# A change to a kernel

A Trainium2 kernel in Tile. Each change is traced through the code before it is run; then its result is given, and at the end why.

## The inputs

From the reference program:

~~~python
D_MODEL = 1024
BATCH = 1
SEQ = 128
DEPTH = 1
DEC_BATCH = 1
DEC_SEQ = 512
PAST_LEN = 256
GRID_W = 64
ML_HEADS = 4
ML_HEAD_DIM = D_MODEL // ML_HEADS
ML_WIDTH = ML_HEADS * ML_HEAD_DIM
DA_HEADS = 8
DA_HEAD_DIM = D_MODEL // (2 * DA_HEADS)
DA_V_DIM = 2 * DA_HEAD_DIM
DA_QK_WIDTH = 2 * DA_HEADS * DA_HEAD_DIM
DA_WIDTH = DA_HEADS * DA_V_DIM
D_FF = 2816
N_MOD = 9
N_GATE_COLS = 4 * ML_HEADS
CHUNK = 128
Q_BLOCK = 128
ROPE_BASE = 10000.0
EPS = 1e-6
IN_SIZES = (ML_WIDTH, ML_WIDTH, ML_WIDTH, ML_WIDTH, N_GATE_COLS,
            DA_QK_WIDTH, DA_QK_WIDTH, DA_WIDTH, D_MODEL, D_MODEL)
D_IN = 4 * ML_WIDTH + N_GATE_COLS + 2 * DA_QK_WIDTH + DA_WIDTH + 2 * D_MODEL
kernel_name = 'diffusion_hybrid_mlstm_diffattn_step'
~~~

The reference program's inputs, by name, type and shape:

~~~text
x_prompt: float32 [1, 128, 1024]
x_sample: float32 [1, 512, 1024]
c: float32 [1, 1024]
cache_k: float32 [1, 1, 256, 8, 2, 64]
cache_v: float32 [1, 1, 256, 8, 128]
state_C: float32 [1, 1, 2, 4, 256, 256]
state_n: float32 [1, 1, 2, 4, 256]
state_m: float32 [1, 1, 2, 4]
c_ctx: float32 [1024]
w_ada: float32 [1, 1024, 9216]
b_ada: float32 [1, 9216]
g_norm: float32 [1, 3, 1024]
ffn1_w1: float32 [1, 1024, 2816]
ffn1_w3: float32 [1, 1024, 2816]
ffn1_w2: float32 [1, 2816, 1024]
ffn2_w1: float32 [1, 1024, 2816]
ffn2_w3: float32 [1, 1024, 2816]
ffn2_w2: float32 [1, 2816, 1024]
w_in: float32 [1, 1024, 9232]
b_gate: float32 [1, 16]
g_qn: float32 [1, 64]
g_kn: float32 [1, 64]
lam_q1: float32 [1, 64]
lam_k1: float32 [1, 64]
lam_q2: float32 [1, 64]
lam_k2: float32 [1, 64]
g_sub: float32 [1, 128]
g_mh: float32 [1, 4, 256]
w_br_m: float32 [1, 1024, 1024]
w_br_d: float32 [1, 1024, 1024]
w_out: float32 [1, 1024, 1024]
~~~

## The kernel

This version passes the check below. Parts that the changes do not touch are left out, as marked.

~~~python
from contextlib import ExitStack, contextmanager
import concourse.bass as bass
import concourse.tile as tile
from concourse import mybir
from concourse._compat import with_exitstack
F32 = mybir.dt.float32
F32R = mybir.dt.float32r
BF16 = mybir.dt.bfloat16
AF = mybir.ActivationFunctionType
ALU = mybir.AluOpType
AX = mybir.AxisListType
PSUM = bass.MemoryType.PSUM
DRAM = bass.MemoryType.DRAM
D = 1024
F = 2816
NS = 512
NP = 128
T = NS + NP
HALF = T // 2
KT = D // 128
# ... lines 21 to 26 left out
def tile_trunk(ctx: ExitStack, tc: tile.TileContext, a: dict):
# ... lines 28 to 42 left out
    def act(*args, **kw):
        return placed(nc.scalar.activation(*args, **kw))
# ... lines 45 to 65 left out
    def natural_log_exp():
        tc.keep_in_program_order(nc.scalar.preload_act_table_set("natural_log_exp_and_others"))
    cp = ctx.enter_context(tc.tile_pool(name="const", bufs=1))
    rawp = ctx.enter_context(tc.tile_pool(name="raw", bufs=2))
    wp = ctx.enter_context(tc.tile_pool(name="wring", bufs=2))
    hp = ctx.enter_context(tc.tile_pool(name="hh", bufs=1))
    dp = ctx.enter_context(tc.tile_pool(name="scratch", bufs=1, space=DRAM))
    in_order = [True]
    def dma(out, in_):
        ins = nc.sync.dma_start(out=out, in_=in_)
        if in_order[0]:
            tc.keep_in_program_order(ins)
        return ins
    def load(pool, shape, src, **kw):
        t = pool.tile(shape, F32, **kw)
        dma(t, src)
        return t
    right = ExitStack()
    ntmp = right.enter_context(tc.tile_pool(name="ntmp", bufs=1, side="right"))
    def residual():
        stack = ExitStack()
        pool = stack.enter_context(tc.tile_pool(name="x1", bufs=1, side="right", reuse_waits="tile"))
# ... lines 88 to 108 left out
    def half(hf):
        return slice(hf * HALF, (hf + 1) * HALF)
    def load_raw(src):
        return load(rawp, [128, 2048], src, tag="raw", name="raw")
    def split_into(h, lo, src, raw=None):
        raw = load_raw(src) if raw is None else raw
# ... lines 115 to 117 left out
    def split_w(src, pool=None, tag="w", raw=None):
# ... lines 119 to 126 left out
    class Banks:
        def __init__(self, pool):
            self.pool, self.order = pool, list(range(8))
        def tile(self, shape, dtype, tag, name):
            i = self.order.pop(0)
            self.order.append(i)
            return self.pool.tile(shape, dtype, tag=f"b{i}", name=name)
# ... lines 134 to 137 left out
    def rstd_of(pool, ss, inv_n, shape, tag, bufs=1, ytag=None, ybufs=1):
# ... lines 139 to 174 left out
    def add_residual(x, ps, d, hf, gate):
        c0 = hf * HALF
        for s0, s1, j in SEGS[hf]:
            ins = stt(x[d][:, s0:s1], ps[:, s0 - c0 : s1 - c0], gate[:, d, j : j + 1], x[d][:, s0:s1], ALU.mult, ALU.add)
# ... lines 179 to 183 left out
    FIRST_GROUPS = ((0, 4), (4, 8), (8, FB))
    def acc_tile(psum):
        return psum.tile([128, 512], F32, tag="mm", name="ps_f")[:, :HALF]
    class Granule:
        def __init__(self, nk, fetch):
            self.nk, self.fetch = nk, fetch
        def load(self):
            self.raw = rawp.tile([128, 2048], F32, tag="raw", name="raw")[:, : 512 * self.nk].rearrange("p (k n) -> p k n", n=256)
            return self.fetch(self.raw)
        def two(self, pool, tag, n, bufs):
            return [pool.tile([128, n], F32R, tag=tag + c, name="w" + tag, bufs=bufs)[:, : n // 4 * self.nk] for c in "HL"]
        def parts(self, fp):
            nk, raw = self.nk, self.raw
            lo, hi = raw[:, :, 0:128], raw[:, :, 128:256]
            B, C = self.two(fp, "B", 1024, 2), self.two(fp, "C", 512, 3)
# ... lines 199 to 217 left out
    class Whole(Granule):
        def split(self, fp=None, t=None):
            flat = self.raw.rearrange("p k n -> p (k n)")
            n = 512 * self.nk
            if t is not None:
                pass
            elif fp is None:
                t = [((0, n, h),) for h in self.two(wp, "w", 2048, None)]
            else:
                B, C = ([fp.tile([128, m], F32R, tag=tag + c, name="w" + tag, bufs=b) for c in "HL"] for tag, m, b in (("B", 1024, 2), ("C", 512, 3)))
                t = [((0, 1024, B[i]), (1024, n, C[i])) for i in range(2)]
            for (c0, c1, lw) in t[1]:
                ((h0, h),) = [(p0, p) for p0, p1, p in t[0] if p0 <= c0 and c1 <= p1]
                h = h[:, c0 - h0 : c1 - h0]
                act(h, flat[:, c0:c1], AF.Copy)
                tt(vec, lw, flat[:, c0:c1], h.bitcast(F32), ALU.subtract)
            self.t = t
# ... lines 235 to 239 left out
    class Winograd:
        def operand_sums(self, pair):
# ... lines 242 to 245 left out
            places = {
# ... lines 247 to 283 left out
        def copy_of(self, p, tag, bufs=1):
# ... lines 285 to 287 left out
        def products(self, work, between, then=(), ahead=None, prepared=False, narrow=0):
# ... lines 289 to 294 left out
            if ahead is not None:
                with tc.issue_after(work[0][0].split_at):
                    work[1][0].parts(self.fp)
                with tc.issue_after(work[1][0].parts_at):
                    ahead()
            for i, (gr, A, done, used) in enumerate(work):
# ... lines 301 to 304 left out
                if i + 2 < n:
                    work[i + 2][0].load()
                elif then:
                    then[i + 2 - n].load()
                if not last and (i > 0 or ahead is None):
                    with tc.issue_after(gr.split_at):
                        work[i + 1][0].parts(self.fp)
# ... lines 312 to 316 left out
                act(Y, X, AF.Copy)
# ... lines 318 to 322 left out
                if not last:
                    work[i + 1][0].sums()
                elif then:
                    then[0].split()
# ... lines 327 to 350 left out
        def add(self, p, u):
            t = self.tmp.tile([128, HALF], F32, tag="nrt", name="t")
            tt(vec, t, p, u, ALU.add)
            return t
    class HalfStep(Winograd):
        def __init__(self, n, fp, tmp, psum, w1, w3, w2, summed):
            self.summed = summed
            self.fp, self.tmp, self.psum, self.w1, self.w3, self.w2 = fp, tmp, psum, w1, w3, w2
            hm = [hp.tile([128, 2, 2, 4, HALF], F32R, tag=t, name="hm") for t in ("hH", "hL")]
            self.part = {(0, 0): hm[0][:, 0], (1, 0): hm[0][:, 1], (1, 1): hm[1][:, 0], (0, 1): hm[1][:, 1]}
            self.g_dram = dp.tile([7, 128, 2, FB, HALF], F32, name=f"g_dram{n}")
            self.up = [
                Granule(4, lambda raw, src=src: dma(raw, src)) for b in range(1, FB) for src in (w1[b], w3[b])
# ... lines 364 to 372 left out
        def begin_gated(self, b):
            self.Q, n = (Q, 8) if b in self.summed else (PLAIN_Q, 4)
            self.SO = self.fp.tile([128, 8, HALF], F32, tag="SO", name="SO")[:, :n]
        def silu_tile(self, f, hf):
            return self.tmp.tile([128, HALF], F32, tag=("nsq", "nt")[f], name="s", bufs=2)
        def gate_plain(self, f, hf, p):
            s = self.silu_tile(f, hf)
            self.at_act = act(s, p[0], AF.Silu)
            tt(vec, self.SO[:, self.Q[f, hf]], p[1], s, ALU.mult)
        def store_g(self, SO, b):
            n = 4
            if b in self.summed:
                self.gated_sums(SO)
                n = 7
            for tag, c0, c1 in (("gA", 0, 4), ("gB", 4, 7)):
# ... lines 388 to 394 stand in the diff
        def gated_sums(self, SO):
            tt(vec, SO[:, S1], SO[:, A21], SO[:, A22], ALU.add)
            tt(vec, SO[:, S3], SO[:, A11], SO[:, A21], ALU.subtract)
            tt(vec, SO[:, S2], SO[:, S1], SO[:, A11], ALU.subtract)
            tt(vec, SO[:, S4], SO[:, A12], SO[:, S2], ALU.subtract)
        def up_done(self, b):
            box = {}
            def of_w1(f, hf, p, u):
                box[f, hf] = s = self.silu_tile(f, hf)
                if u is not None:
                    self.at_vec = tt(vec, s, p, u, ALU.add)
                    p = s
                act(s, p, AF.Silu)
            def of_w3(f, hf, p, u):
                if (f, hf) == (0, 0):
                    self.begin_gated(b)
                    box["SO"] = self.SO
                if u is not None:
                    p = self.add(p, u)
                self.at_vec = tt(vec, box["SO"][:, self.Q[f, hf]], p, box.pop((f, hf)), ALU.mult)
                if len(box) == 1:
                    self.store_g(box["SO"], b)
            return of_w1, of_w3
        def fetch_w2(self, b0, b1, j):
            def f(raw):
                n = b1 - b0
                for h in range(2):
                    ins = dma(raw[:, h * n : (h + 1) * n], self.w2[b0:b1, :, h, 256 * j : 256 * j + 256].rearrange("b p n -> p b n"))
                return ins.ins
# ... lines 424 to 429 left out
        def run_first(self, x, gate, final, between, ahead):
            work, up = self.work, self.ops
            down = {q: [Whole(b1 - b0, self.fetch_w2(b0, b1, j)) for j in range(4)] for q, (b0, b1) in enumerate(FIRST_GROUPS) if q != 1}
            at = [
# ... lines 434 to 437 left out
            def fetch(q, i, eng=nc.gpsimd):
                b0, b1 = FIRST_GROUPS[q]
                eng.dma_start(out=at[q][i][:, :, : b1 - b0].bitcast(F32), in_=self.g_dram[i, :, :, b0:b1, :])
            def moving(q, moves):
                return lambda i: fetch(q, moves[i]) if i in moves else None
            work[-1][3] = moving(0, {S1: 0, S2: 1, A12: 3, S3: 2})
            self.products(work, between, down[0][:2], ahead, prepared=True)
            x = x()
            def unit(q, j, f, hf):
# ... lines 447 to 449 left out
                for kh in range(2):
                    op = at[q][PLAIN_Q[kh, hf]]
                    for b in range(n):
                        w = [down[q][j].w(i, n * kh + b, f) for i in range(2)]
                        mm3(p, *w, op[:, 0, b], op[:, 1, b], kh + b == 0, kh == 1 and b == n - 1)
                self.at_vec = add_residual(x, p, 2 * j + f, hf, gate)
            def seven(j):
                def done(f, hf, p, u):
                    if u is not None:
                        p = self.add(p, u)
                    self.at_vec = add_residual(x, p, 2 * j + f, hf, gate)
                b0, b1 = FIRST_GROUPS[1]
                used = moving(2, {A11: 0, A12: 2, S3: 3} if j == 3 else {})
                return [Granule(b1 - b0, self.fetch_w2(b0, b1, j)), lambda i: at[1][i], done, used]
            mid = [seven(j) for j in range(4)]
            for j in range(4):
                loaded = (down[0][j + 2] if j < 2 else mid[j - 2][0]).load()
                if 0 < j:
# ... lines 468 to 474 stand in the diff
                for hf in range(2):
                    between(len(work) + j, hf)
                    for f in range(2):
                        unit(0, j, f, hf)
                    if (j, hf) == (3, 0):
                        fetch(1, A12)
                        fetch(1, S3)
# ... lines 482 to 488 stand in the diff
            self.products(mid, between_seven, down[2][:2], prepared=True)
            for j in range(4):
# ... lines 491 to 497 stand in the diff
                        unit(2, j, f, hf)
                        final(2 * j + f, hf)
            for j in range(1, 4):
                for f in range(2):
                    unit(2, j, f, 1)
                    final(2 * j + f, 1)
        def run(self, x, gate, final, ahead, aside):
# ... lines 505 to 507 left out
            down = [Whole(n, self.fetch_w2(0, n, j)) for j in range(4)]
            up = self.ops
            at = [[up[i] for i in (A11, S1, S2, A12)], [up[i] for i in (S3, S4, A22)], None]
            def fetch(q, i, eng=nc.sync):
                b0, b1 = ((0, n), *GROUPS)[q]
                eng.dma_start(out=at[q][i][:, :, : b1 - b0].bitcast(F32), in_=self.g_dram[i, :, :, b0:b1, :])
            work = self.up_work()
            work[-1][3] = lambda i: {A11: lambda: fetch(0, 0), S1: lambda: fetch(0, 1), S2: lambda: fetch(0, 2), A12: lambda: fetch(0, 3)}.get(i, nothing)()
            def between(i, at):
                if (i, at) == (0, 1):
                    with tc.issue_after(work[1][0].split_at):
                        aside(i, at)
                else:
                    aside(i, at)
            self.products(work, between, down[:2], ahead)
            at[1] += [self.fp.tile([128, 2, 4, HALF], F32R, tag=tag, name="op") for tag in ("gA", "SO")] + at[0][:2]
            x = x()
            def down_done(q, j):
                def done(f, hf, p, u):
# ... lines 527 to 529 left out
                    add_residual(x, p, d, hf, gate)
# ... lines 531 to 535 left out
                return done, used
            last = [
                [Granule(b1 - b0, self.fetch_w2(b0, b1, j)), lambda i, q=q: at[q][i], *down_done(q, j)]
                for q, (b0, b1) in zip((1, 2), GROUPS) for j in range(4)
            ]
            at[2] = at[0][2:] + at[1][:5]
            moves = {A11: S2, S1: A12, S2: S3, A12: A22, S3: S4}
            for j in range(4):
                ahead = down[j + 2] if j < 2 else last[j - 2][0]
                loaded = ahead.load()
                with tc.issue_after(loaded):
                    for i in ((A11, S1), (S2, A12), (S3,), ())[j]:
                        fetch(1, i)
                if j < 3:
                    down[j + 1].split()
                else:
                    last[0][0].parts(self.fp)
                    last[0][0].sums()
                for hf in range(2):
                    for f in range(2):
                        p = acc_tile(self.psum)
                        for kh in range(2):
                            op = at[0][PLAIN_Q[kh, hf]]
                            for b in range(n):
                                w = [down[j].w(i, n * kh + b, f) for i in range(2)]
                                mm3(p, *w, op[:, 0, b], op[:, 1, b], kh + b == 0, kh == 1 and b == n - 1)
                        add_residual(x, p, 2 * j + f, hf, gate)
# ... lines 563 to 565 left out
            def load_last(load=last[3][0].load):
                with tc.issue_after(load()):
# ... lines 568 to 571 left out
    csil_dram = dp.tile([2, D], F32, name="csil_dram")
# ... lines 573 to 575 left out
    class Columns:
        def __init__(self, n):
            self.todo, self.then, self.next, self.left = list(range(n)), {}, [], [8] * (n // 8)
        def place(self, n, csil, load, ahead=2):
            self.n, self.csil, self.load, self.ahead = n, csil, load, ahead
            self.fetch()
# ... lines 582 to 585 left out
        def tile(self, behind=None):
            self.n -= 1
            n, (raw, junk) = self.todo.pop(0), self.next.pop(0)
            ct = 16 + n
            with ExitStack() as st:
                if behind is not None:
                    st.enter_context(tc.issue_after(behind.ins))
                for v in range(2):
                    placed(vec.tensor_tensor_reduce(
                        out=junk, in0=raw, in1=self.csil[:, v, :], op0=ALU.mult, op1=ALU.add, scale=1.0, scalar=0.0,
                        accum_out=mod[:, ct, v : v + 1],
                    ))
            self.fetch()
            m = n // 8
            self.left[m] -= 1
            if self.left[m] == 0:
                j = slice(16 + 8 * m, 24 + 8 * m)
                tt(vec, mod[:, j, :], mod[:, j, :], b_ada[:, j, None].to_broadcast([128, 8, 2]), ALU.add)
                if m in self.then:
                    self.then[m]()
    x_dram = dp.tile([128, KT, T], F32, name="x_dram")
    hh2 = []
    stats = []
    with ExitStack() as ph:
        fp = ph.enter_context(tc.tile_pool(name="ffn1", bufs=1))
        psum = Banks(ph.enter_context(tc.tile_pool(name="ps1", bufs=1, space=PSUM)))
        small = fp.tile([128, 768], F32, tag="gA", name="small")
# ... lines 613 to 617 left out
        natural_log_exp()
        hs = HalfStep(1, fp, ntmp, psum, a["w1a"], a["w3a"], a["w2a"], range(*FIRST_GROUPS[1]))
        class Opening:
# ... lines 621 to 623 left out
            def load(self, k):
                self.raw[k] = load(fp, [128, 2048], a["w_ada_k"][k], tag=("s1", "s2", "s4", "SO")[k % 4], name="raw_a")
# ... lines 626 to 635 left out
            def squares(self, hf, r):
                p, q = (
                    fp.tile([128, 1024], F32R, tag="B" + c, name="sq", bufs=2)[:, : 2 * HALF].bitcast(F32).rearrange("p (d n) -> p d n", d=2)
# ... lines 639 to 683 left out
            def columns(self, k):
# ... lines 685 to 691 left out
            def norm(self, hf, d):
                c0 = hf * HALF
# ... lines 694 to 703 left out
        raws = [rawp.tile([128, 2048], F32, tag="raw", name="raw") for _ in range(2)]
# ... lines 705 to 716 left out
        def step(ps, k, hf, between=None):
# ... lines 718 to 735 left out
        psum.order = [4, 5, 6]
# ... lines 737 to 760 left out
        psum.order = [0, 1, 2, 3, 4, 5, 6, 7]
        first = acc()
        psum.order = [4, 5, 6]
        for k in range(KT):
            def ahead(k=k):
                if k + 1 < KT:
                    start.columns(k + 1)
# ... lines 768 to 773 left out
                elif k % 2 == 0 and k + 2 < KT:
# ... lines 775 to 796 left out
        hs.work = hs.up_work()
        gated = [hs.work.pop(0)[2] for _ in range(2)]
# ... lines 799 to 802 left out
        psum.order = [4, 5, 6, 7, 0, 1, 2, 3]
        second = acc()
        w1 = [fp.tile([128, n], F32R, tag=tag, name="w" + tag, bufs=bufs) for tag, n, bufs in (("gA", 2048, 1), ("gB", 2048, 1))]
        for k in range(KT):
# ... lines 807 to 811 left out
            if k == 5:
                whole[0].split(t=[((0, 2048, w1[0]),), ((0, 2048, w1[1]),)])
# ... lines 814 to 817 left out
        end, at_act = start.at_vec, hs.at_act
# ... lines 819 to 821 left out
        def whole_units(w, gate, order):
            for f, hf in order:
# ... lines 824 to 826 left out
                gate(f, hf, p, None)
        whole_units(whole[0], gated[0], ((0, 1), (1, 1), (0, 0), (1, 0)))
        with tc.issue_after(end.ins), tc.issue_after(at_act.ins):
            third, fourth = hs.operand_sums(lambda r: x_all[:, 2 * r : 2 * r + 2, :])
        whole[1].split()
        hs.up[3].load()
        hs.store_g(hs.SO, 0)
        whole_units(whole[1], gated[1], ((0, 0), (1, 0), (0, 1), (1, 1)))
        with tc.issue_after(end.ins), tc.issue_after(at_act.ins):
            hs.work[0][0].parts(fp)
            hs.work[0][0].sums()
        columns = Columns(56)
        columns.then = {
# ... lines 840 to 842 left out
        def load_columns(src):
            raw = ada_p[0].tile([128, D], F32, tag="raw", name="raw_a", bufs=2)
            nc.gpsimd.dma_start(out=raw, in_=src)
            return raw, ada_p[1]
        ada = ExitStack()
        ada_p = []
        def begin_columns():
            with tc.issue_after(hs.work[1][0].split_at):
                fourth()
            x_stack.close()
            pool = ada.enter_context(tc.tile_pool(name="ada", bufs=1, side="right", reuse_waits="tile"))
            csil = pool.tile([128, 2, D], F32, name="csil")
            dma(csil, a["c_rows"].partition_broadcast(128))
# ... lines 856 to 871 stand in the diff
                    ada.close()
                    box["x"] = residual()
                    for hf in range(2):
# ... lines 875 to 892 stand in the diff
        def to_mixing(d, hf):
            if not stats:
                stats.extend(Stats(box["l"], h, ntmp) for h in range(2))
            stats[hf].add(d)
            if d % 2:
                dma(x_dram[:, d - 1 : d + 1, half(hf)], box["x"][1][:, d - 1 : d + 1, half(hf)])
            if (d, hf) == (2, 1):
                hh2.extend(hh_tiles(hp))
                norm2(psum, 0)
        def norm2(psum, hf):
            rs = stats[hf].rstd(psum)
            xa, (hH, hL), shift = box["x"][1], hh2, m_of(3)
            for g in range(4):
                xs = xa[:, 2 * g : 2 * g + 2, half(hf)]
                tt(vec, xs, xs, rs[:, None, :].to_broadcast([128, 2, HALF]), ALU.mult)
# ... lines 908 to 915 left out
                ins = tt(vec, hL[:, 2 * g : 2 * g + 2, half(hf)], xs, hH[:, 2 * g : 2 * g + 2, half(hf)].bitcast(F32), ALU.subtract)
            return ins.ins
        class Now:
            def __getitem__(self, d):
                return box["l"][d]
        x = Now()
        hs.run_first(resid, half_m[:, 0], to_mixing, lambda i, at: modulation(i + 2, at), third)
    x_stack = box["x"][0]
# ... lines 924 to 941 left out
    def feat_unit(psum, w, mt, hf, evac, z=None):
        cs = half(hf)
        p = psum.tile([128, 512], F32, tag="mm", name="ps_p")
        p = p[:, :HALF]
# ... lines 946 to 953 left out
    class Fill:
# ... lines 955 to 959 left out
        def granule(self, src, units):
            self.q.append([src, units, None, None])
        def high(self, i):
            if i < len(self.q) and self.q[i][2] is None:
# ... lines 964 to 966 left out
                act(h, raw, AF.Copy)
                self.lows.append(lambda: tt(vec, lo, raw, h.bitcast(F32), ALU.subtract))
                return True
        def low(self):
            if self.lows:
                self.lows.pop(0)()
# ... lines 973 to 1004 left out
        def slot(self, least=1, weight=1.0):
# ... lines 1006 to 1014 left out
    def feat_units(psum, evac, z=None):
# ... lines 1016 to 1036 left out
    psum = att.enter_context(tc.tile_pool(name="ps2", bufs=5, space=PSUM))
# ... lines 1038 to 1040 left out
        raw = load(rawp, [128, KT, 128], a["w_g"], tag="raw", name="wg_raw")
# ... lines 1042 to 1056 left out
        for hf in range(2):
# ... lines 1058 to 1338 left out
    def load_columns_raw(src):
        t = rawp.tile([128, 2048], F32, tag="raw", name="raw_a")
# ... lines 1341 to 1359 left out
    def token(project):
        src, make = project
# ... lines 1362 to 1406 left out
    class Gates(Winograd):
# ... lines 1408 to 1414 left out
        def place_of_fourth(self):
            return self.fp.tile([128, 2, 4, HALF], F32R, tag="s6", name="S")
# ... lines 1417 to 1444 left out
    tok_group(psum, [(w_q, i, e_q) for i in (2, 3, 4)], lambda k: None)
# ... lines 1446 to 1451 left out
    tok_group(psum, [(w_k, i, e_k) for i in (2, 3, 4)], lambda k: None)
    for k in range(KT):
        for hf in range(2):
            gate_step(hf, k)
    G.work[1][0].load()
    def tables():
# ... lines 1458 to 1476 left out
        for nm, g in (("q", g_q), ("k", g_k)):
            A = qk.tile([128, 4, 64], F32, name="ropeA" + nm)
            B = qk.tile([128, 4, 64], F32, name="ropeB" + nm)
# ... lines 1480 to 1485 left out
    rope_p[0] = early.enter_context(tc.tile_pool(name="early", bufs=1, side="right", reuse_waits="tile"))
# ... lines 1487 to 1494 left out
    G.products(G.work, between, narrow=2)
# ... lines 1496 to 1498 left out
    ap = att.enter_context(tc.tile_pool(name="att", bufs=1, reuse_waits="tile"))
# ... lines 1500 to 1514 left out
    def aside(hd, qi, part):
        if hd == 0:
            for _ in range(ROWS.get((qi, part), 0)):
                next(rows, None)
        if part == 0:
            with written():
                fill.low()
        if part == 1 and hd == 1 and qi in (1, 2):
            gate_load(qi - 1)
        if part == 0 and hd == 1 and qi in (2, 3):
            gate_cols()
# ... lines 1526 to 1533 left out
    for hd in range(8):
# ... lines 1535 to 1565 left out
        if hd < 7:
            N = heads[hd + 1]
# ... lines 1568 to 1598 left out
    ada = ExitStack()
    ada_p = ada.enter_context(tc.tile_pool(name="ada2", bufs=1, side="right"))
    mp = ml.enter_context(tc.tile_pool(name="ml", bufs=1, reuse_waits="tile"))
    psum = ml.enter_context(tc.tile_pool(name="ps3", bufs=8, space=PSUM, reuse_waits="tile"))
    mask = load(mp, [128, 2, 128], a["mask"], name="mask")
    fill.pace(1.4, 1)
    class Memory:
        def __init__(self, h):
            self.h = h
        def load(self, fetch=nc.sync.dma_start):
            h = self.h
            self.P = mp.tile([128, 5, 2, 128], F32, tag="P", name="P", bufs=2)
            self.va = mp.tile([128, 5, 258], F32, tag="va", name="va", bufs=2)
            for d in range(2):
                fetch(
                    out=self.P[:, :, d, :], in_=nm_dram[32 * d + h].partition_broadcast(128).rearrange("p (c t) -> p c t", c=5)
                )
            fetch(out=self.va[:, :, 0:256], in_=v_dram[h])
            vec.memset(self.va[:, :, 256:257], 1.0)
            vec.memset(self.va[:, :, 257:258], 0.0)
            for d in range(2):
                tt(vec, self.P[:, :, d, :], self.P[:, :, d, :], mask[:, d, None, :].to_broadcast([128, 5, 128]), ALU.add)
            self.ktok = mp.tile([128, 5, 256], F32, tag="ktok", name="mktok", bufs=2)
            self.hs = mp.tile([128, 5, 256], F32, tag="hs", name="hs", bufs=2)
# ... lines 1623 to 1639 left out
        def cell(self, i, d, accumulate, inter, update):
# ... lines 1641 to 1648 left out
            if inter:
# ... lines 1650 to 1653 left out
                num = mp.tile([128, 258], F32, tag="num", name="num", bufs=3)
                act(num, p2, AF.Copy, scale=cols[:, i, 2, hd : hd + 1])
                tt(vec, num, p1, num, ALU.add)
            if update:
                wv_ = mp.tile([128, 258], F32, tag="wv", name="wv", bufs=2)
                act(wv_, va[:, i, :], AF.Copy, scale=cols[:, i, 1, hd : hd + 1])
                if inter:
                    new = mp.tile([128, 2, 258], F32, tag=f"C{d}", name="C", bufs=2)
                else:
                    new = mp.tile([128, 2, 258], F32, tag="N", name="Cn", bufs=1)
                for dt in range(2):
# ... lines 1665 to 1669 left out
                    else:
                        act(new[:, dt, :], p3, AF.Copy)
# ... lines 1672 to 1675 left out
            den = mp.tile([128, 1], F32, tag="den", name="den", bufs=4)
            ts(den, num[:, 256:257], cols[:, i, 3, hd : hd + 1], ALU.max)
            stt(den, num[:, 256:257], -1.0, den, ALU.mult, ALU.max)
            self.at_vec = vec.reciprocal(den, den)
            if accumulate:
                stt(hs[:, i, :], num[:, 0:256], den, hs[:, i, :], ALU.mult, ALU.add)
            else:
                act(hs[:, i, :], num[:, 0:256], AF.Copy, scale=den)
        def gate(self):
            h = self.h
            self.so = load(mp, [128, 2, T], o_dram[:, 2 * h : 2 * h + 2, :], tag="so", name="so")
            act(self.so, self.so, AF.Ln, bias=1.0)
            act(self.so, self.so, AF.Exp, scale=-1.0)
            self.g = load(mp, [128, 256], a["g_mh"][h].partition_broadcast(128), tag="g_mh", name="g_mh")
        def stats(self):
            ss = mp.tile([128, 5], F32, tag="hss", name="hss")
            for i in range(5):
                junk = mp.tile([128, 256], F32, tag="hjunk", name="hjunk")
                act(junk, self.hs[:, i, :], AF.Square, accum_out=ss[:, i : i + 1])
            self.rs = rstd_of(mp, ss, 1.0 / 256, [128, 5], "hs")
        def finish(self, i):
            hs, so = self.hs, self.so
# ... lines 1698 to 1702 left out
            tt(vec, so[:, :, tok], p[:, 0:256].rearrange("p (a b) -> p a b", a=2), so[:, :, tok], ALU.mult)
            if self.h == 3:
                for dt in range(2):
                    z = zHL[6 + dt]
                    act(z[0][:, tok], so[:, dt, tok], AF.Copy)
                    tt(vec, z[1][:, tok], so[:, dt, tok], z[0][:, tok].bitcast(F32), ALU.subtract)
            elif i == 4:
                nc.sync.dma_start(out=zT_dram[:, 2 * self.h : 2 * self.h + 2, :], in_=so)
    def split_part(src, dst):
        act(dst[:, 0], src, AF.Copy)
        tt(vec, dst[:, 1], src, dst[:, 0].bitcast(F32), ALU.subtract)
        return dst[:, 0], dst[:, 1]
    aHL = []
    def attended():
        k = len(aHL)
        if k % 3 == 0:
            attended.raw = load(rawp, [128, min(3, KT - k), T], aT_dram[:, k : min(k + 3, KT), :], tag="raw", name="a_raw")
        if k < 4:
            t = in_pools["k"].tile([128, 2, T], F32R, tag=f"k{k}", name="aHL")
        else:
            tag = ("ktok", "P", "va", "hs")[k - 4]
            t = mp.tile([128, 2, T], F32R, tag=tag, name="aHL", bufs=2)
        aHL.append(split_part(attended.raw[:, k % 3], t))
    mem = [Memory(h) for h in range(4)]
    in_order[0] = True
    mem[0].load(dma)
    mem[0].load_c()
# ... lines 1730 to 1736 stand in the diff
        mem[0].prep(i)
        fill.slot(0, 0.5)
    for h in range(4):
        m = mem[h]
        later = [[] for _ in range(10)]
        if h < 3:
            mem[h + 1].load()
# ... lines 1744 to 1748 left out
        if h == 3:
            for k in range(KT):
                later[2 + k].append(attended)
        later[9].append(m.gate)
        steps = [(s, 0, s >= 2, True, s < 3) if d == 0 else (3 - s, 1, s >= 2, True, s < 3) for s in range(4) for d in range(2)]
        steps += [(4, d, d == 1, False, True) for d in range(2)]
        for n, (st, then) in enumerate(zip(steps, later)):
            if st[0] == 4 and st[1] == 0 and h < 3:
                mem[h + 1].load_c()
            m.cell(*st)
            if n in ((3, 6, 8), (1, 3, 6, 8), (1, 4, 7), ())[h]:
                columns.tile(m.at_vec)
            for f in then:
                f()
            fill.slot(0)
        m.stats()
    fill.drain()
    y1 = pairs("q", "y1")
    zH, zL = hh_tiles(hp)
    zHL = [(zH[:, k], zL[:, k]) for k in range(KT)]
    sig = [None]
    def gate_of(src, g, mt, hf, **kw):
        if (mt, hf) == (0, 0):
            sig[0] = load(shape=[128, 2, T], src=src[:, 2 * g : 2 * g + 2, :], name="sig", **kw)
            act(sig[0], sig[0], AF.Sigmoid)
        return sig[0][:, mt, half(hf)]
    def d_evac(g):
        def f(p, mt, hf):
            t = gate_of(gd_dram, g, mt, hf, pool=mp, tag=("ktok", "P", "va", "hs")[g], bufs=2)
            tt(vec, y1[g][:, mt, half(hf)], p, t, ALU.mult)
        return f
    for g in range(4):
        fill.granule(a["w_brd"][g], feat_units(psum, d_evac(g), aHL))
    for i in range(5):
        fill.one()
        mem[3].finish(i)
    for k in range(6):
        if k % 3 == 0:
# ... lines 1787 to 1792 stand in the diff
            columns.tile()
    ml.close()
    mix.close()
    psum = Banks(ctx.enter_context(tc.tile_pool(name="ps4", bufs=1, space=PSUM)))
    tmp = ctx.enter_context(tc.tile_pool(name="tmp", bufs=1))
    out = ExitStack()
    zp = out.enter_context(tc.tile_pool(name="yy", bufs=1))
    x_pairs = [pair("k", i, "x") for i in range(2)]
    def load_columns_pair(src):
        raw = pair("k", 2, "raw_a").rearrange("p a t -> p (a t)")[:, :D]
        nc.gpsimd.dma_start(out=raw, in_=src)
        return raw, junk
    junk = pair("k", 3, "junk").rearrange("p a t -> p (a t)")[:, :D]
    columns.place(6, csil2, load_columns_pair, 1)
    with tc.tile_pool(name="gate", bufs=1) as gp:
        yH, yL = hh_tiles(zp)
        yHL = [(yH[:, k], yL[:, k]) for k in range(KT)]
        def m_evac(g):
            def f(p, mt, hf):
                cs = half(hf)
                t = gp.tile([128, HALF], F32, tag="ym", name="ym", bufs=3)
                tt(vec, t, p, gate_of(gm_dram, g, mt, hf, pool=gp, tag="sig", bufs=2), ALU.mult)
                tt(vec, t, t, y1[g][:, mt, cs], ALU.add)
                d = 2 * g + mt
                act(yH[:, d, cs], t, AF.Copy)
                tt(vec, yL[:, d, cs], t, yH[:, d, cs].bitcast(F32), ALU.subtract)
# ... lines 1819 to 1821 left out
        for g in range(2):
            nc.sync.dma_start(out=x_pairs[g], in_=x_dram[:, 2 * g : 2 * g + 2, :])
        while fill.q:
            fill.units(2)
            if columns.n:
                columns.tile()
                if not columns.n:
                    x_pairs += [pair("k", i, "x") for i in range(2, 4)]
                    for g in range(2, 4):
                        nc.sync.dma_start(out=x_pairs[g], in_=x_dram[:, 2 * g : 2 * g + 2, :])
    ada.close()
    x = [x_pairs[d // 2][:, d % 2, :] for d in range(KT)]
    fp = out.enter_context(tc.tile_pool(name="out", bufs=1))
# ... lines 1835 to 1842 left out
    W.append(split_w(a["w_out"][2], fp, "w2"))
    raw = load_raw(a["w_out"][3])
    t = [in_pools["q"].tile([128, 1024], F32R, tag=f"q{i}", name="wo") for i in range(4)]
    for i in range(2):
        r = raw[:, i * 1024 : (i + 1) * 1024]
        act(t[i], r, AF.Copy)
# ... lines 1849 to 1851 left out
    hs = HalfStep(2, None, tmp, psum, a["w1b"], a["w3b"], a["w2b"], range(GROUPS[0][0], FB))
    st = [Stats(x, hf, tmp) for hf in range(2)]
    x2_dram = dp.tile([128, KT, T], F32, name="x2_dram")
    def out_units(hf):
        def evac(p, mt, hf):
            d = 2 * g + mt
            add_residual(x, p, d, hf, m5)
            nc.sync.dma_start(out=x2_dram[:, d, half(hf)], in_=x[d][:, half(hf)])
# ... lines 1860 to 1865 left out
    def normed(hf):
        if hf == 0:
            natural_log_exp()
        rs = st[hf].rstd(psum)
        c0 = hf * HALF
        shift = m_of(6)
        for g in range(4):
            xs = x_pairs[g][:, :, half(hf)]
            tt(vec, xs, xs, rs[:, None, :].to_broadcast([128, 2, HALF]), ALU.mult)
            for d in (2 * g, 2 * g + 1):
                for s0, s1, j in SEGS[hf]:
                    xd, sc, sh = x[d][:, s0:s1], scale[:, 2, d, j : j + 1], shift[:, d, j : j + 1]
                    act(hs.hh(d, hf)[0][:, s0 - c0 : s1 - c0], xd, AF.Identity, scale=sc, bias=sh)
# ... lines 1879 to 1884 left out
    for hf in range(2):
        out_units(hf)
    W = [split_w(src) for src in (a["w1b"][0], a["w3b"][0])]
    out.close()
    queries_of.close()
    hs.fp = ctx.enter_context(tc.tile_pool(name="ffn2", bufs=1, reuse_waits="tile"))
# ... lines 1891 to 1905 left out
                hs.plain(ps[f, i], W[i], f, 1, k)
    for f in range(2):
        hs.gate_plain(f, 1, (ps[f, 0], ps[f, 1]))
    third, fourth = hs.operand_sums(lambda r: x_pairs[r])
    SO = hs.SO
    places = []
    def load_columns_pair(src):
        raw = pair("k", 2, "raw_a").rearrange("p a t -> p (a t)")[:, :D]
        nc.gpsimd.dma_start(out=raw, in_=src)
        return raw, places[2]
    def aside(i, at):
        if (i, at) == (0, 1):
            fourth()
            hs.store_g(SO, 0)
        elif (i, at) == (1, 1):
            places.extend(pair("k", j, n).rearrange("p a t -> p (a t)")[:, :D] for j, n in ((0, "csil"), (1, "csil"), (3, "junk")))
# ... lines 1922 to 1930 stand in the diff
    def residual_pairs():
        x[:] = [x_pairs[d // 2][:, d % 2, :] for d in range(KT)]
        return x
    hs.run(
        residual_pairs, half_m[:, 1], lambda d, hf: nc.sync.dma_start(out=a["y"][:, d, half(hf)], in_=x[d][:, half(hf)]),
        third, aside,
    )
_OUTS = {
    "y": (128, 8, 640), "new_k": (128, 1024), "new_v": (128, 1024),
    "new_c": (2, 4, 128, 2, 258), "new_m": (2, 4, 1),
}
def lay_out(inputs):
# ... lines 1943 to 1946 left out
    def cols(w):
        return w.reshape(8, 128, w.shape[1] // 256, 256).transpose(2, 1, 0, 3)
    def rows(w):
        return w.reshape(w.shape[0] // 256, 2, 128, 1024).transpose(0, 2, 1, 3)
    x = np.concatenate([i["x_sample"][0], i["x_prompt"][0]], 0)
    o["x"] = x.T.reshape(8, 128, 640).transpose(1, 0, 2)
# ... lines 1953 to 1961 left out
    o["b_ada"] = i["b_ada"][0].reshape(72, 128).T
# ... lines 1963 to 1965 left out
    o["w_ada_c"] = wa[:, 2048:].T.reshape(28, 2, 128, 1024).transpose(0, 2, 1, 3)
# ... lines 1967 to 1971 left out
    at = 0
    for n, width in (("mq", 1024), ("mk", 1024), ("mv", 1024), ("mo", 1024), ("g", 16), ("dq", 1024), ("dk", 1024), ("dv", 1024), ("gm", 1024), ("gd", 1024)):
        s = w[:, at : at + width]
        at += width
# ... lines 1976 to 2049 left out
~~~

## The check

Each version is built for the chip and then run in the instruction-level simulator with its race detector on. The run must end, and the outputs must be finite and agree with the reference within bounds. A version can fail by a data race, a semaphore race, a deadlock, NaN or inf, wrong values, a read of memory that it has not written, or a refusal by the build. The simulator fills memory that was never written with NaN and refuses most reads of bytes that still belong to an earlier tile. Tile gives a tile its slot at its first write; tiles of one tag take their slots in the order in which the code first writes them, while other ready work may be reordered; a deadlock over slots is found when the kernel is built.

## Change 1, to the kernel above

~~~diff
--- before.py
+++ after.py
@@ -388,7 +388,7 @@
                 if c0 < n:
                     g = self.fp.tile([128, 2048 if c0 else 2560], F32R, tag=tag, name="g")
                     g = g[:, : 2 * (c1 - c0) * HALF].rearrange("p (v s n) -> p v s n", v=2, s=c1 - c0)
-                    act(g[:, 0], SO[:, c0:c1], AF.Copy)
+                    self.at_act = act(g[:, 0], SO[:, c0:c1], AF.Copy)
                     tt(vec, g[:, 1], SO[:, c0:c1], g[:, 0].bitcast(F32), ALU.subtract)
                     for i in range(2):
                         nc.sync.dma_start(out=self.g_dram[c0:c1, :, i, b, :].rearrange("s p n -> p s n"), in_=g[:, i].bitcast(F32))
@@ -468,7 +468,8 @@
                     with tc.issue_after(loaded):
                         fetch(1, (A11, S1, S2)[j - 1], nc.sync)
                 if j < 3:
-                    down[0][j + 1].split()
+                    with tc.issue_after(self.at_act.ins):
+                        down[0][j + 1].split()
                 else:
                     mid[0][0].parts(self.fp)
                     mid[0][0].sums()
@@ -482,7 +483,7 @@
             fetch(1, A22)
             fetch(1, S4)
             def between_seven(i, hf):
-                if (i, hf) == (2, 0):
+                if (i, hf) == (3, 0):
                     at[2][1] = self.fp.tile([128, 2, 3, HALF], F32R, tag="gA", name="op")
                     fetch(2, 1)
                 between(len(work) + 4 + i, hf)
@@ -491,7 +492,8 @@
                 if j < 2:
                     down[2][j + 2].load()
                 if j < 3:
-                    down[2][j + 1].split(self.fp if j < 2 else None)
+                    with tc.issue_after(self.at_vec.ins):
+                        down[2][j + 1].split(self.fp if j < 2 else None)
                 for hf in range(1 if j else 2):
                     between(len(work) + 8 + j, hf)
                     for f in range(2):
@@ -856,16 +858,16 @@
             act(csil, csil, AF.Silu)
             nc.sync.dma_start(out=csil_dram, in_=csil[0:1])
             ada_p.extend((pool, pool.tile([128, D], BF16, name="junk")))
-            columns.place(11, csil, load_columns)
+            columns.place(10, csil, load_columns)
         box = {}
         places = []
         def modulation(i, at):
             if i < 20:
                 if (i, at) == (2, 1):
                     begin_columns()
-                if at and (3 <= i < 18 and not (6 <= i < 14 and i % 2)):
+                if (i, at) == (16, 0) or at and i in (3, 4, 5, 7, 9, 11, 14, 15, 16):
                     columns.tile(hs.at_vec)
-                elif at and i == 18:
+                elif at and i == 17:
                     csil = fp.tile([128, 2, D], F32, tag="gB", name="csil")
                     places.append(csil)
                     dma(csil, csil_dram.partition_broadcast(128))
@@ -875,18 +877,19 @@
                         dma(box["x"][1][:, :, half(hf)], a["x"][:, :, half(hf)])
             elif at or i < 24:
                 if (i, at) == (20, 0):
-                    natural_log_exp()
+                    with tc.issue_after(hs.at_act.ins):
+                        natural_log_exp()
                     g = fp.tile([128, 2 * 4 * HALF], F32, tag="SO", name="ada")
-                    raws = [g[:, i * D : (i + 1) * D] for i in range(2)]
+                    raws = [t[:, i * D : (i + 1) * D] for t in (g, fp.tile([128, 2 * 4 * HALF], F32, tag="gA", name="ada")) for i in range(2)]
                     junk = g[:, 2 * D :].bitcast(BF16)
                     def load_columns(src):
                         raws.append(raws.pop(0))
                         nc.gpsimd.dma_start(out=raws[0], in_=src)
                         return raws[0], junk
-                    columns.place(13, places[0], load_columns)
+                    columns.place(14, places[0], load_columns, 4)
                 for _ in range(TILES.get((i, at), 0)):
                     columns.tile(hs.at_vec)
-        TILES = {(20, 1): 1, (21, 0): 1, (21, 1): 2, (22, 0): 1, (22, 1): 2, (23, 0): 1, (23, 1): 1, (24, 1): 1, (25, 1): 1, (26, 1): 1, (28, 1): 1}
+        TILES = {(20, 1): 1, (21, 0): 1, (21, 1): 2, (22, 0): 1, (22, 1): 2, (23, 0): 2, (23, 1): 1, (24, 1): 1, (25, 1): 1, (26, 1): 1, (26, 0): 1}
         def resid():
             box["l"] = [box["x"][1][:, d, :] for d in range(KT)]
             return box["l"]
@@ -1730,7 +1733,7 @@
     csil2 = ada_p.tile([128, 2, D], F32, name="csil")
     dma(csil2, csil_dram.partition_broadcast(128))
     in_order[0] = False
-    columns.place(18, csil2, load_columns_raw, 1)
+    columns.place(10, csil2, load_columns_raw, 1)
     with written():
         fill.units(2)
     for i in range(5):
@@ -1787,6 +1790,12 @@
             raw = load(rawp, [128, 3, T], zT_dram[:, k : k + 3, :], tag="raw", name="z_raw")
         act(zH[:, k], raw[:, k % 3], AF.Copy)
         tt(vec, zL[:, k], raw[:, k % 3], zH[:, k].bitcast(F32), ALU.subtract)
+    def load_columns_so(src):
+        t = mp.tile([128, 2, T], F32, tag="so", name="raw_a").rearrange("p a t -> p (a t)")[:, :D]
+        nc.gpsimd.dma_start(out=t, in_=src)
+        return t, junk
+    junk = mp.tile([128, 2, 258], F32, tag="N", name="junk", bufs=1).rearrange("p a n -> p (a n)")[:, : D // 2].bitcast(BF16)
+    columns.place(8, csil2, load_columns_so, 1)
     while fill.q:
         fill.one()
         if columns.n:
@@ -1922,9 +1931,9 @@
             for v in range(2):
                 nc.sync.dma_start(out=places[v], in_=csil_dram[v].partition_broadcast(128))
             columns.place(8, Two(places[:2]), load_columns_pair, 1)
-        elif at and 3 <= i < 3 + 15 and i % 2 == 1:
+        elif (i, at) == (16, 0) or at and 3 <= i < 16 and i % 2 == 1:
             columns.tile(hs.at_vec)
-        elif (i, at) == (18, 1):
+        elif (i, at) == (17, 1):
             x_pairs[:] = pairs("k", "x")
             for g in range(4):
                 nc.sync.dma_start(out=x_pairs[g], in_=x2_dram[:, 2 * g : 2 * g + 2, :])
~~~

### Trace

1. The hunks, in order.
   - `store_g`: `self.at_act` now names the last ACT split copy into the `gA`/`gB` tiles.
   - `run_first`, first down loop: the splits `down[0][1..3]` (wring tiles) are traced inside `issue_after(self.at_act.ins)`.
   - `between_seven`: the new `gA` tile `at[2][1]` and `fetch(2, 1)` move from (2, 0) to (3, 0).
   - Last down loop: the splits `down[2][1..3]` go behind `self.at_vec.ins`.
   - `modulation`: first batch 11 to 10 columns; csil in `gB` and the residual pool move from i == 18 to 17; the second batch grows from 13 to 14 columns with four raw places, two in `SO` and two in `gA`, four ahead; `TILES` is rewritten.
   - Memory phase: `columns.place(18...)` becomes `place(10...)`.
   - After zH: a new batch of 8 in tag `so`, with junk in tag `N`.
   - Second half step: column trips and the trip for reloading x move.

2. `at_act`. The old `gate_plain` already sets `self.at_act`, and `at_act.ins` is read in passing code, so the attribute and its type exist before any new use. `store_g` traces its ACT copies inside `self.products(work, ...)`, before the down loop. An edge from a later split to an earlier instruction of the same engine points backward in program order. The split's ACT copies gain the edge; its vector subtractions do not. No cycle arises here.

3. `at_vec` in the last loop. `self.at_vec = add_residual(...)` is set by the `seven` done callbacks and by `unit`. At j = 0 it is the last mid product, at j = 1 and 2 the last unit traced. Each edge again points backward. Closed.

4. Trip numbers of `modulation`. `F` = 2816 with 256-wide blocks gives FB = 11. `hs.up` holds w1 and w3 for b = 1..10, 20 granules. Two entries are popped into `gated`, and `hs.up[3].load()` precedes use of `hs.work[1]`, so `len(work)` is 18. The lambda adds 2: products give i = 2..19, the first down loop 20..23, mid 24..27, the last loop 28..31.

5. First batch. `(i, at) == (16, 0) or at and i in (3, 4, 5, 7, 9, 11, 14, 15, 16)` gives 1 + 9 = 10 tiles, equal to `place(10, ...)`. The last is (16, 1), before `ada.close()` at (17, 1). `gB` was last needed by `store_g` of summed block b = 7, whose w3 is work index 11, that is i = 13. The csil tile at i = 17 follows it. `box["x"]` is set before `x = x()`. Closed.

6. Second batch, places and sizes. `g` and the new `gA` tile are 2·4·320 = 2560 floats each, the width that `store_g` already gives `gA`. Two 1024-float raws fit in each; `g[:, 2048:]` leaves 512 floats, 1024 bf16 of junk. The rotation `raws.append(raws.pop(0))` starting from [g0, g1, A0, A1] places loads 1, 2, 3, 4 in g1, A0, A1, g0. Load 14 is therefore in A0, the first half of the `gA` tile.

7. Second batch, count. The new `TILES` values sum to 1+1+2+1+2+2+1+1+1+1+1 = 14, which matches `place(14, ...)` as a table. Is each key reached? The guard in front of them is unchanged: `elif at or i < 24:`. For (23, 0), i < 24 holds. For (24, 1), (25, 1) and (26, 1), `at` is 1. For the new key (26, 0), `at` is 0 and 26 < 24 is false, so the branch is skipped. The old keys at i >= 24 all had at = 1: (24,1), (25,1), (26,1), (28,1). Only 13 tiles are taken. This stays open and is followed.

8. State after the batch: 10 + 13 = 23 columns done, `self.n` = 1, and `self.next` still holds the pair for column 14 of the batch, because four are fetched ahead; its raw is A0 in `gA` and its junk lies in `SO`. `Columns.fetch` itself is left out, but `place(14, ..., 4)` with four raw places shows loading ahead, and `tile` pops `self.next` before it fetches, so one pair must already be loaded when n is 1.

9. Who reads that pair? `columns.place(10, csil2, load_columns_raw, 1)` sets n, csil and load and does not clear `next`. The first `columns.tile(m.at_vec)` of the memory phase does `self.next.pop(0)` and traces a vector read of A0 and a write of the junk in `SO`, after the `ffn1` pool has closed.

10. Effect on slots. The pool's tiles are one per tag unless `bufs` is given. `at[2][1] = self.fp.tile(..., tag="gA")` at mid (3, 0) (i = 27) needs the `gA` slot, first written by `fetch(2, 1)`. A tile's release depends on all its accessors, and the ada `gA` tile now has one in the memory phase. That accessor is placed behind `m.at_vec`, a vector instruction fed by mLSTM data, which in turn come from the hidden state that `run_first` finishes. `run_first` cannot finish without `fetch(2, 1)`. So the fetch waits for the read, and the read waits for the fetch. The moved (3, 0) point suits a batch finished by (26, 1); with the skipped tile it is not.

11. A second consequence: group 2 (columns 16..23) has `left` = 1 at the end of `ffn1`, so the bias addition on `mod` and any `then[2]` are not traced before `norm2`, which at (d, hf) = (2, 1) depends on the modulation of that layer. The `then` table is left out. If the build got through, that would give a read of unwritten modulation values. At the end 55 of 56 columns are done, so the last group is also incomplete.

12. The remaining batches. Memory: `(3, 6, 8), (1, 3, 6, 8), (1, 4, 7), ()` is 10 tiles for `place(10)`. The `so` batch: 1280 floats hold 1024, and `N` is 516 floats, of which 512 become 1024 bf16; `gate`, `finish` and `cell` are the earlier users. The totals 10 + 14 + 10 + 8 + 6 + 8 give 56 as intended. The last batch takes (16, 0) plus odd i from 3 to 15, 8 tiles, before (17, 1) reloads the x pairs into the `k` places. These close as counts.

13. Weighing. Ordering edges, sizes and the other counts close. The certain fault is the key (26, 0) behind `elif at or i < 24:`. It leaves a column pending in `gA`, whose next tile is needed inside `run_first`, while the pending read is traced in the memory phase. The wait cycle over the `gA` slot is met first, when the kernel is built. Should Tile instead let the slot go before the pending read, the failure would be a stale read or unwritten modulation columns. The forecast is a deadlock.

Verdict before the run: it deadlocks (chance of passing: 4 in 100).

### Result

The version deadlocked.

~~~text
DeadlockException: Deadlock detected!
Tile op_4036 (needed by I-4037, InstDMACopy from kernel.py::440) is waiting for a slot of tag 'gA' of pool 'ffn1' (bufs=1); all of that tag's slots are held by ada_3197.
Tile raw_4658 (needed by I-4659, InstDMACopy from kernel.py::75) is waiting for a slot of tag 'raw' (without tag= or offset=, a tile's tag is its name) of pool 'raw' (bufs=2); all of that tag's slots are held by raw_4178, raw_4283.
If the tiles on a line above must be live at the same time, raise bufs= for their tag or give some of them another tag.
  line 2056, in kernel: build(nc, {k: v.shape for k, v in o.items()})
  line 2041, in build: with tile.TileContext(nc, schedule_with_timeline_sim=True) as tc:
~~~

## Trying a fix

Steps 7 to 10 found it: `elif at or i < 24:` skips the new key (26, 0). The pending fourteenth load keeps `ada_3197` in the only `gA` slot, so `op_4036`, needed by I-4037, waits. The `raw_4658` line, held by `raw_4178` and `raw_4283`, is likely downstream. Widening the guard keeps the intended trip.

~~~diff
--- before.py
+++ after.py
@@ -876,5 +876,5 @@
                     for hf in range(2):
                         dma(box["x"][1][:, :, half(hf)], a["x"][:, :, half(hf)])
-            elif at or i < 24:
+            elif at or i < 27:
                 if (i, at) == (20, 0):
                     with tc.issue_after(hs.at_act.ins):
~~~

With the guard at 27, (26, 0) takes its tile, all 14 are consumed by (26, 1), and `gA` is free of columns before (3, 0), which is trip 27. Trips (24, 0) and (25, 0) find no entry and take nothing. The batches then total 56. The main risk is a fault hidden by this deadlock, such as another slot wait or a race around the four raw places or the `so` and `N` tiles; it weighs less than the closed count. Chance of passing: 85 in 100.

The patched version passed the check.

The run confirms that the guard was the fault: with trip (26, 0) reached, the build and check pass, though the patched version was not run on a chip. The patch cures the fault and gives up no part of the change, since trips (24, 0) and (25, 0) have no entry. Setting `(26, 1): 2` in `TILES` instead would be another place to mend. The tie of the `raw` line to the same stall stays a likelihood.

## Why change 1 failed

The deciding rule is in the code: `TILES` is looked up only behind the guard, so a key that the guard turns away takes no column, whatever the table sums to. Before the change every key at i >= 24 had at = 1 and passed, and the raw places of the second batch lay in `SO` alone, so no column load held `gA`.

On a chip. The build stops while the instructions are being ordered, so no program exists and nothing reaches a chip.

The trace in hindsight. The forecast was right, and by the real cause. Step 7 decided it by testing each key against the guard; steps 6, 8, 9 and 10 supplied the place, the pending pair, its late reader and the cycle.

Steps 8 and 9 rested on the left-out `fetch`; the tag and holder in the message support them. Step 11's unwritten modulation values rest on left-out lines and were never reached, because the build stopped first. The patched version lacks that fault: its first two batches take 10 + 14 = 24 columns, which completes group 2.

To carry over. When a schedule table gets a new key, test that key against every guard in front of the lookup instead of only summing the table. With loads ahead over rotating places, find for each tile the last load that it holds, and whether the read of that load is traced before that tag's next tile.
